# A change to a kernel

A Trainium2 kernel in raw Bass. Each change is traced through the code before it is run; then its result is given, and at the end why.

## The inputs

From the reference program:

~~~python
D_MODEL = 2048
BATCH = 1
SEQ = 256
DEPTH = 2
CHUNK = 64
N_MIXERS = 2
N_ATTN_LAYERS = (DEPTH + 1) // 2
N_GLA_LAYERS = DEPTH // 2
DIFF_HEAD_DIM = 128
DIFF_HEADS = D_MODEL // (2 * DIFF_HEAD_DIM)
Q_BLOCK = 128
GLA_HEADS = 4
GLA_KEY_DIM = D_MODEL // 2
GLA_VAL_DIM = D_MODEL
GLA_DK = GLA_KEY_DIM // GLA_HEADS
GLA_DV = GLA_VAL_DIM // GLA_HEADS
GLA_GATE_RANK = 16
GLA_GATE_TAU = 16.0
D_FF = 4 * D_MODEL
DN_ALPHA = (2.0 * DEPTH) ** 0.25
DN_BETA = (8.0 * DEPTH) ** -0.25
LN_EPS = 1e-5
RMS_EPS = 1e-6
kernel_name = "hybrid_diffattn_gla_deepnorm_encoder"
_drawn_inputs = setup_inputs
def setup_inputs(seed: int = 0) -> dict:
    key = jax.random.key(seed)
    ks = jax.random.split(key, 20)
    D = D_MODEL
    NA, NG = N_ATTN_LAYERS, N_GLA_LAYERS
    def nrm(k, shape, scale):
        return jax.random.normal(k, shape, jnp.float32) * scale
    x = nrm(ks[0], (BATCH, SEQ, D), 1.0)
    qk_cols = 4 * DIFF_HEADS * DIFF_HEAD_DIM
    v_cols = 2 * DIFF_HEADS * DIFF_HEAD_DIM
    attn_w_qkv = jnp.concatenate(
        [nrm(ks[1], (NA, D, qk_cols), D ** -0.5),
         nrm(ks[2], (NA, D, v_cols), D ** -0.5 * DN_BETA)], axis=-1)
    attn_w_o = nrm(ks[3], (NA, v_cols, D), v_cols ** -0.5 * DN_BETA)
    attn_lambda = nrm(ks[4], (NA, 4, DIFF_HEAD_DIM), 0.1)
    attn_subln = 1.0 + nrm(ks[5], (NA, 2 * DIFF_HEAD_DIM), 0.01)
    gla_w_in = jnp.concatenate(
        [nrm(ks[6], (NG, D, 2 * GLA_KEY_DIM), D ** -0.5),
         nrm(ks[7], (NG, D, GLA_VAL_DIM), D ** -0.5 * DN_BETA),
         nrm(ks[8], (NG, D, GLA_VAL_DIM), D ** -0.5),
         nrm(ks[9], (NG, D, GLA_GATE_RANK), D ** -0.5)], axis=-1)
    gla_w_gk2 = nrm(ks[10], (NG, GLA_GATE_RANK, GLA_KEY_DIM), GLA_GATE_RANK ** -0.5)
    gla_b_gk = nrm(ks[11], (NG, GLA_KEY_DIM), 0.01)
    gla_norm = 1.0 + nrm(ks[12], (NG, GLA_DV), 0.01)
    gla_w_o = nrm(ks[13], (NG, GLA_VAL_DIM, D), GLA_VAL_DIM ** -0.5 * DN_BETA)
    mlp_w1 = nrm(ks[14], (DEPTH, D, D_FF), D ** -0.5 * DN_BETA)
    mlp_w2 = nrm(ks[15], (DEPTH, D_FF, D), D_FF ** -0.5 * DN_BETA)
    ln_g = 1.0 + nrm(ks[16], (DEPTH, 2, D), 0.01)
    ln_b = nrm(ks[17], (DEPTH, 2, D), 0.01)
    return {"x": x,
            "attn_w_qkv": attn_w_qkv, "attn_w_o": attn_w_o,
            "attn_lambda": attn_lambda, "attn_subln": attn_subln,
            "gla_w_in": gla_w_in, "gla_w_gk2": gla_w_gk2, "gla_b_gk": gla_b_gk,
            "gla_norm": gla_norm, "gla_w_o": gla_w_o,
            "mlp_w1": mlp_w1, "mlp_w2": mlp_w2,
            "ln_g": ln_g, "ln_b": ln_b}
def setup_inputs(seed=0):
    import zlib
    import numpy as np
    out = dict(_drawn_inputs(seed))
    spreads = {}
    factors = {'attn_subln': 8.0, 'gla_b_gk': 8.0, 'gla_norm': 8.0, 'ln_g': 2.692, 'ln_b': 2.732}
    for name, (base, spread) in spreads.items():
        noise = np.random.default_rng([zlib.crc32(name.encode()), seed]).standard_normal(out[name].shape)
        drawn = base * np.exp(spread * noise) if base else spread * noise
        out[name] = __import__('jax').numpy.asarray(drawn.astype(out[name].dtype))
    for name, factor in factors.items():
        out[name] = (out[name] * factor).astype(out[name].dtype)
    return out
~~~

## The kernel

This version passes the check below. Parts that the changes do not touch are left out, as marked.

~~~python
import math
from contextlib import ExitStack
import concourse.bass as bass
from concourse import mybir
F32 = mybir.dt.float32
F32R = mybir.dt.float32r
ALU = mybir.AluOpType
ACT = mybir.ActivationFunctionType
P = 128
D = 2048
SEQ = 256
TB = SEQ // P
KT = D // P
COLS = 512
TILES = 4
KPT = KT // TILES
QUARTERS = D // COLS
DEPTH = 2
FF = 4 * D
CHUNKS = FF // D
# ... lines 21 to 28 left out
KEY = D // 2
DK = KEY // GLA_HEADS
DKT = DK // P
DV = D // GLA_HEADS
# ... lines 33 to 39 left out
G_MLP = [G_WO + QUARTERS, 0]
G_GLA = G_MLP[0] + 8 * CHUNKS
G_VR = G_GLA + 4
G_GWO = G_VR + 2 * GLA_HEADS
G_MLP[1] = G_GWO + QUARTERS
COLS_MLP = [2 * PAIRS, 2 * PAIRS + 4 * CHUNKS + 4]
COLS_GLA = 2 * PAIRS + 4 * CHUNKS
RES_MLP = [QUARTERS, 2 * QUARTERS + 4 * CHUNKS]
RES_GWO = QUARTERS + 4 * CHUNKS
ROWS_WO = PAIRS
ROWS_MLP = [ROWS_WO + QUARTERS, 0]
ROWS_VR = ROWS_MLP[0] + 4 * CHUNKS
# ... lines 52 to 57 stand in the diff
    with ctx:
        def sb(name, shape, dt=F32):
            return ctx.enter_context(nc.sbuf_tensor(name, shape, dt))
        def sem(name):
# ... lines 62 to 68 stand in the diff
        f_at = nc.sbuf_base
        F_hold = sb("F_hold", [P, f_bytes // 4])
        F = nc.alloc_sbuf_tensor_at("F", [P, KT, 2, SEQ], F32R, offset=f_at)
        G = nc.alloc_sbuf_tensor_at("G", [P, GLA_HEADS, DKT, 4, SEQ], F32, offset=f_at)
        G_QD, G_KI, G_D, G_R = range(4)
        wz_hi = sb("wz_hi", [P, KT, RANK], F32R)
        wz_lo = sb("wz_lo", [P, KT, RANK], F32R)
        work = sb("work", [P, 7168])
        ident = sb("ident", [P, P])
        b_gk = sb("b_gk", [P, KEY // P])
        ln_stats = sb("ln_stats", [P, TB, QUARTERS, 6])
# ... lines 80 to 85 stand in the diff
        inv_sum = sb("inv_sum", [P, 4])
        neg_lam_inv = sb("neg_lam_inv", [P, 2])
        lam_parts = sb("lam_parts", [P, 4])
        neg_lam = sb("neg_lam", [P, 1])
        sq_sum = sb("sq_sum", [P, 2, 2])
        rms_rstd = sb("rms_rstd", [P, 2, 2, 2])
        chunk_decay = sb("chunk_decay", [P, GLA_HEADS * DKT, 2])
        def part(at, *dims):
            n = math.prod(dims)
# ... lines 95 to 100 left out
        ln_gb = part(0, 2, D)
# ... lines 102 to 105 left out
        v_rows = part(2048, TB, COLS)
# ... lines 107 to 132 left out
        ps = ctx.enter_context(nc.psum_tensor("ps", [P, 8, COLS], F32))
        x_loaded = [sem(f"x_loaded{q}") for q in range(QUARTERS)]
        raw_full = [sem(f"raw_full{j}") for j in range(TILES)]
        small_loaded = sem("small_loaded")
        gb_loaded = sem("gb_loaded")
        gk2_loaded = sem("gk2_loaded")
        gain_loaded = sem("gain_loaded")
        out_stored = sem("out_stored")
        consts_ready = sem("consts_ready")
# ... lines 142 to 147 stand in the diff
        res_added = sem("res_added")
        ln_dve = sem("ln_dve")
        ln_var = sem("ln_var")
        ln_pow = sem("ln_pow")
        ln_quarter = sem("ln_quarter")
        ln_turned = sem("ln_turned")
        x_hi = sem("x_hi")
        x_lo = sem("x_lo")
        res_scaled = sem("res_scaled")
# ... lines 157 to 213 left out
        w_1 = [mlp_w1[m].rearrange("(t p) n -> p t n", p=P) for m in range(DEPTH)]
# ... lines 215 to 219 left out
        def place(L, i):
            return (i % TB, i // TB) if L == 0 else (i // QUARTERS, i % QUARTERS)
        block = ctx.enter_context(nc.Block())
        @block.sync
        def _(sp):
            def load_group(g, w, col, row=0):
                for j in range(TILES):
                    sp.wait_ge(lo_ready, 4 * g + j - 3)
                    sp.dma_start(raw[:, j], w[:, bass.ds(row + KPT * j, KPT), bass.ds(col, COLS)]
                                 ).then_inc(raw_full[j], 16)
            for q in range(QUARTERS):
                c = slice(q * COLS, (q + 1) * COLS)
                for t in range(TB):
                    sp.dma_start(res[:, t, c], x_rows[:, t, c]).then_inc(x_loaded[q], 16)
                sp.dma_start(raw[:, q], w_qkv[:, KPT * q:KPT * (q + 1), 0:COLS]).then_inc(raw_full[q], 16)
            load_group(1, w_qkv, D)
            with sp.Fori(0, PAIRS - 1) as c:
                load_group(3 * c + 2, w_qkv, 2 * D + COLS * c)
                load_group(3 * c + 3, w_qkv, COLS * c + COLS)
                load_group(3 * c + 4, w_qkv, COLS * c + (D + COLS))
            load_group(3 * PAIRS - 1, w_qkv, 2 * D + COLS * (PAIRS - 1))
            with sp.Fori(0, QUARTERS) as q:
                load_group(q + G_WO, w_o, COLS * q)
            def load_mlp(m):
                with sp.Fori(0, CHUNKS) as ch:
                    with sp.Fori(0, QUARTERS) as q:
                        load_group(8 * ch + q + G_MLP[m], w_1[m], D * ch + COLS * q)
                    with sp.Fori(0, QUARTERS) as q:
                        load_group(8 * ch + q + (G_MLP[m] + 4), w_2[m], COLS * q, KT * ch)
            load_mlp(0)
            with sp.Fori(0, 4) as q:
                load_group(q + G_GLA, w_in, COLS * q)
            with sp.Fori(0, GLA_HEADS) as h:
                load_group(2 * h + G_VR, w_in, COLS * h + 2 * KEY)
                load_group(2 * h + (G_VR + 1), w_in, COLS * h + (2 * KEY + D))
            with sp.Fori(0, QUARTERS) as q:
                load_group(q + G_GWO, w_go, COLS * q)
            load_mlp(1)
            for i in range(TB * QUARTERS):
                t, q = place(4, i)
                c = slice(q * COLS, (q + 1) * COLS)
                sp.wait_ge(ln_quarter, 8 * 3 + i + 1)
                sp.dma_start(out_rows[:, t, c], res[:, t, c]).then_inc(out_stored, 16)
            sp.wait_ge(out_stored, 16 * TB * QUARTERS)
        @block.gpsimd
        def _(pool):
            def load_gb(layer, i):
                for n, src in enumerate((ln_g, ln_b)):
                    pool.dma_start(ln_gb[:, n, :], src[layer, i].partition_broadcast(P)).then_inc(gb_loaded, 16)
            def scale_residual(L):
                for i in range(TB * QUARTERS):
                    t, q = place(L, i)
# ... lines 272 to 277 stand in the diff
                    pool.tensor_tensor(ln_rstd[:, t, 1:2], ln_rstd[:, t, 0:1], minus_half[:, 0:1],
                                       ALU.pow).then_inc(ln_pow, 1)
            def rms_power(n, hp):
                pool.wait_ge(ms_ready, n + 1)
                pool.tensor_tensor(rms_rstd[:, hp, 1, :], rms_rstd[:, hp, 0, :], minus_half[:, :],
                                   ALU.pow).then_inc(rms_pow, 1)
            def gla_power(h):
                pool.wait_ge(gms_ready, h + 1)
                pool.tensor_tensor(rms_rstd[:, 0, 1, :], rms_rstd[:, 0, 0, :], minus_half[:, :],
# ... lines 287 to 300 left out
            pool.dma_start(wz_raw, w_in[:, :, 2 * KEY + 2 * D:]).then_inc(small_loaded, 16)
            scale_residual(0)
            with pool.Fori(0, PAIRS) as c:
                rms_power(2 * c, 0)
                rms_power(2 * c + 1, 1)
            pool.wait_ge(o_turned, HEADS)
            load_gb(0, 0)
            ln_powers(1)
# ... lines 309 to 314 stand in the diff
            pool.dma_start(w_gk2[0:RANK, :], gla_w_gk2[0]).then_inc(gk2_loaded, 16)
            sm = scan_mask.rearrange("p (c t) -> p c t", t=CHUNK)
            pool.memset(scan_mask, 1.0).then_inc(consts_ready, 1)
            pool.wait_ge(consts_ready, 7)
            pool.memset(sm[:, :, 0:1], 0.0).then_inc(consts_ready, 1)
            def stage_keys(h):
                if not isinstance(h, int) or h:
                    pool.wait_ge(pairs_done, h)
                pool.tensor_copy(part(0, 2048), G[:, bass.ds(h, 1)].rearrange("p h a b c -> p (h a b c)")
# ... lines 324 to 338 left out
            with pool.Fori(0, GLA_HEADS - 1) as h:
                mask_pairs(h)
                stage_keys(h + 1)
                gla_power(h)
                gain_r(h)
            mask_pairs(GLA_HEADS - 1)
            gla_power(GLA_HEADS - 1)
            gain_r(GLA_HEADS - 1)
            pool.wait_ge(go_turned, 2 * GLA_HEADS)
            load_gb(1, 0)
            ln_powers(3)
# ... lines 350 to 355 stand in the diff
            def mm(o, w, m, start, stop):
                return pe.matmul(o, w, m, start=start, stop=stop)
            def rows_pass(g, t, acts, after=None):
                acc = ps[:, 4 * t, :]
                for j in range(TILES):
                    if t == 0:
                        pe.wait_ge(lo_ready, 4 * g + j + 1)
                    for k in range(KPT):
                        a = 4 * j + k
                        first, last = a == 0, a == KT - 1
                        mm(acc, acts[:, a, 0, blk(t)], hi[:, j, k, :], first, False)
                        mm(acc, acts[:, a, 0, blk(t)], lo[:, j, k, :], False, False)
                        m = mm(acc, acts[:, a, 1, blk(t)], hi[:, j, k, :], False, last)
                    if t == 1:
                        m.then_inc(w_used, 1)
                    elif j == TILES - 1:
                        m.then_inc(first_block_done, 1)
                    if after and (t, j) in after:
                        after[t, j]()
            def rows_late(g, acts, ready, bank_free, after=None):
                for t, tiles in ((0, (0, 1, 2)), (1, (0, 1, 2)), (0, (3,)), (1, (3,))):
                    for j in tiles:
                        if j == 0:
                            pe.wait_ge(*bank_free[t])
                        if t == 0:
                            pe.wait_ge(lo_ready, 4 * g + j + 1)
                            pe.wait_ge(*ready(j))
                        acc = ps[:, 4 * t, :]
                        for k in range(KPT):
                            a = 4 * j + k
                            mm(acc, acts[:, a, 0, blk(t)], hi[:, j, k, :], a == 0, False)
                            mm(acc, acts[:, a, 0, blk(t)], lo[:, j, k, :], False, False)
                            m = mm(acc, acts[:, a, 1, blk(t)], hi[:, j, k, :], False, a == KT - 1)
                        if t == 1:
                            m.then_inc(w_used, 1)
                        elif j == TILES - 1:
# ... lines 392 to 400 stand in the diff
                        for i in range(4):
                            acc = ps[:, 4 * par + i, :]
                            if first:
                                mm(acc, hi[:, j, k, blk(i)], acts[:, a, :, :], True, False)
                            m = mm(acc[:, 0:SEQ], lo[:, j, k, blk(i)], acts[:, a, 0, :], False, False)
                            if not first:
                                m = mm(acc, hi[:, j, k, blk(i)], acts[:, a, :, :], False, last)
                        if k == KPT - 1:
                            m.then_inc(w_used, 1)
                        if after and (j, k) in after:
                            after[j, k]()
            def turn_quarter(L, i):
# ... lines 413 to 419 left out
                for b in range(QUARTERS):
                    m = pe.transpose(ps[:, LN_BANKS[i % 3], blk(b)], res[:, t, blk(4 * q + b)], ident[:, :])
                m.then_inc(ln_turned, 1)
            def cols_by_block(g, L, after=None):
                turn = {(0, 1, 3): 4, (0, 3, 0): 5, (1, 0, 1): 6, (1, 1, 1): 7}
                for t in range(TB):
                    for j in range(TILES):
                        if t == 0:
                            pe.wait_ge(hi_ready, 4 * g + j + 1)
                        else:
                            pe.wait_ge(lo_ready, 4 * g + j + 1)
                        pe.wait_ge(x_lo, 8 * L + QUARTERS * t + j + 1)
                        for k in range(KPT):
                            a = 4 * j + k
                            for i in range(4):
                                acc = ps[:, i, :].rearrange("p (s t) -> p s t", s=2)
                                m = mm(acc[:, :, blk(t)], hi[:, j, k, blk(i)], X[:, a, :, blk(t)], t == 0 and a == 0, False)
                                if t:
                                    m = mm(acc[:, 0, :], lo[:, j, k, blk(i)], X[:, a, 0, :], False, a == KT - 1)
                            if t == 1 and k == KPT - 1:
# ... lines 440 to 442 left out
                            if after and (t, j, k) in after:
                                after[t, j, k]()
            def first_group():
                turn = {(0, 0): 2, (0, 1): 3, (1, 0): 4, (1, 1): 5, (2, 0): 6, (2, 1): 7}
                for j in range(TILES):
                    pe.wait_ge(hi_ready, j + 1)
                    pe.wait_ge(x_lo, 2 * j + 2)
                    for k in range(KPT):
                        a = 4 * j + k
                        for i in range(4):
                            mm(ps[:, i, :], hi[:, j, k, blk(i)], X[:, a, :, :], a == 0, False)
                        if (j, k) in turn:
                            turn_quarter(0, turn[j, k])
                    pe.wait_ge(lo_ready, j + 1)
                    for k in range(KPT):
                        a = 4 * j + k
                        for i in range(4):
                            m = mm(ps[:, i, 0:SEQ], lo[:, j, k, blk(i)], X[:, a, 0, :], False, a == KT - 1)
# ... lines 461 to 495 left out
            def v_group(g, c):
                pe.wait_ge(halves_added, 4 * c + 2)
                rows_pass(g, 0, X, {(0, 1): lambda: scores(2 * c, 0, c)})
                pe.wait_ge(halves_added, 4 * c + 4)
                rows_pass(g, 1, X, {(1, 0): lambda: scores(2 * c + 1, 1, c), (1, 1): lambda: turn_mixed(2 * c, 0)})
            first_group()
            pe.wait_ge(x_lo, 8)
            cols_group(1, 1, X)
            with pe.Fori(0, PAIRS - 1) as c:
# ... lines 505 to 508 left out
                cols_group(3 * c + 3, 0, X, {
# ... lines 510 to 514 left out
                cols_group(3 * c + 4, 1, X)
# ... lines 516 to 521 left out
            def out_groups(g0, r0, n, acts):
                with pe.Fori(0, n) as q:
                    pe.wait_ge(res_added, 2 * q + (2 * r0 - 1))
                    rows_pass(q + g0, 0, acts)
                    pe.wait_ge(res_added, 2 * q + 2 * r0)
                    rows_pass(q + g0, 1, acts)
            def last_out_group(g, r, acts, L):
                pe.wait_ge(res_added, 2 * r - 1)
                rows_pass(g, 0, acts)
                pe.wait_ge(res_added, 2 * r)
                if L == 4:
                    rows_pass(g, 1, acts)
                    return
                rows_pass(g, 1, acts, {(1, 1): lambda: (turn_quarter(L, 0), turn_quarter(L, 1)),
# ... lines 536 to 564 stand in the diff
                        rows_pass(8 * ch + q + (g0 + 5), 0, F)
# ... lines 566 to 573 stand in the diff
            mlp(0, 1)
            def gate_inputs():
                pe.wait_ge(x_lo, 24)
                pe.wait_ge(res_added, 2 * RES_GWO)
                z = ps[0:RANK, 4, :]
                for a in range(KT):
                    if a == 0:
                        mm(z, wz_hi[:, a, :], X[:, a, :, :], True, False)
                    m = mm(z[:, 0:SEQ], wz_lo[:, a, :], X[:, a, 0, :], False, False)
                    if a:
                        m = mm(z, wz_hi[:, a, :], X[:, a, :, :], False, a == KT - 1)
# ... lines 585 to 595 left out
            cols_group(G_GLA + 1, 1, X)
            pe.wait_ge(halves_added, 2 * COLS_GLA + 2)
            cols_group(G_GLA + 2, 0, X)
            pe.wait_ge(halves_added, 2 * COLS_GLA + 4)
            cols_group(G_GLA + 3, 1, X)
# ... lines 601 to 620 left out
            def r_group(h):
                pe.wait_ge(v_copied, 2 * h + (2 * PAIRS + 1))
                rows_pass(2 * h + (G_VR + 1), 0, X, {(0, 0): lambda: key_pairs(h), (0, 3): lambda: weigh_gla(h)})
                pe.wait_ge(v_copied, 2 * h + (2 * PAIRS + 2))
                rows_pass(2 * h + (G_VR + 1), 1, X)
            pe.wait_ge(halves_added, 2 * COLS_GLA + 6)
            rows_pass(G_VR, 0, X)
            pe.wait_ge(halves_added, 2 * COLS_GLA + 8)
            rows_pass(G_VR, 1, X)
            with pe.Fori(0, GLA_HEADS - 1) as h:
                r_group(h)
                pe.wait_ge(r_gated, 2 * h + 1)
                rows_pass(2 * h + (G_VR + 2), 0, X, {(0, 3): lambda: turn_gla(h, 0)})
                pe.wait_ge(r_gated, 2 * h + 2)
                rows_pass(2 * h + (G_VR + 2), 1, X, {(1, 0): lambda: turn_gla(h, 1)})
# ... lines 636 to 639 left out
            out_groups(G_GWO + 1, RES_GWO + 1, QUARTERS - 2, F)
# ... lines 641 to 643 left out
        def _(act):
            def split_hi(g, j):
                act.wait_ge(raw_full[j], 16 * g + 16)
                if not isinstance(g, int) or g:
                    act.wait_ge(w_used, 4 * g + j - 3)
                act.activation(hi[:, j], raw[:, j], ACT.Copy).then_inc(hi_ready, 1)
            def split_some(g, n):
                for j in range(n):
                    split_hi(g, j)
            def split_all(g):
                split_some(g, TILES)
            def copy_halves(g, n, par, dst, slots=2, scale=1.0):
                act.wait_ge(w_used, 4 * g + 4)
                for s in range(2):
# ... lines 658 to 662 left out
                    b = 4 * par + 2 * s
                    d = dst if slots == 1 else dst[:, s]
                    act.activation(d, ps[:, b:b + 2, SEQ:], ACT.Copy, scale=scale).then_inc(half_copied, 1)
            def x_hi_quarter(L, i):
                t, q = place(L, i)
                act.wait_ge(ln_turned, 8 * L + i + 1)
                act.activation(X[:, 4 * q:4 * q + 4, 0, blk(t)],
                               ps[:, LN_BANKS[i % 3], :].rearrange("p (b t) -> p b t", t=P),
                               ACT.Copy).then_inc(x_hi, 1)
            for i in range(TB * QUARTERS):
                x_hi_quarter(0, i)
                if i % 2:
                    split_hi(0, i // 2)
            def exps(n, hp):
                act.wait_ge(neg_max_ready, n + 1)
                for s in range(2):
                    for t, (a, b) in enumerate(((0, P), (P, 384))):
# ... lines 680 to 682 left out
            def copy_mixedT(n, hp):
                act.wait_ge(mixed_turned, n + 1)
                act.activation(mixedT[:, hp, :], ps[:, 3 + 4 * hp, 0:384], ACT.Copy).then_inc(mixedT_ready, 1)
# ... lines 686 to 690 left out
            def o_hi_head(n, hp):
                act.wait_ge(o_turned, n + 1)
                act.activation(F[:, bass.ds(2 * n, 2), 0, :],
                               ps[:, 7 - 2 * hp, :].rearrange("p (e t) -> p e t", e=2), ACT.Copy).then_inc(o_hi, 1)
            def copy_v(k, bank_done, dst):
                act.wait_ge(*bank_done)
                act.activation(dst, ps[:, 4 * k, :], ACT.Copy).then_inc(v_copied, 1)
            def v_window(g, c):
                exps(2 * c, 0)
                copy_v(0, (first_block_done, c + 1), v_rows[:, 0, :])
                split_hi(g + 1, 0)
                exps(2 * c + 1, 1)
                copy_mixedT(2 * c, 0)
                split_hi(g + 1, 1)
                copy_v(1, (w_used, 4 * g + 4), v_rows[:, 1, :])
                split_hi(g + 1, 2)
                split_hi(g + 1, 3)
            split_some(1, 3)
            copy_halves(0, 0, 0, qk_half, 1, Q_SCALE)
            act.wait_ge(small_loaded, 64)
            act.activation(wz_hi[:, :, :], wz_raw, ACT.Copy).then_inc(wz_hi_ready, 1)
            act.wait_ge(lam_dots, 2)
            act.activation(lam_parts[:, 2:4], lam_parts[:, 0:2], ACT.Exp).then_inc(lam_exps, 1)
            split_hi(1, 3)
            split_some(2, 3)
            copy_halves(1, 1, 1, qk_half, 1)
            split_hi(2, 3)
            with act.Fori(0, PAIRS - 1) as c:
                v_window(3 * c + 2, c)
                g = 3 * c + 3
                split_hi(g + 1, 0)
                copy_mixedT(2 * c + 1, 1)
                squares(2 * c, 0)
                split_hi(g + 1, 1)
                squares(2 * c + 1, 1)
                split_hi(g + 1, 2)
# ... lines 727 to 729 left out
                split_hi(g + 1, 3)
                split_some(g + 2, 3)
                copy_halves(g + 1, 2 * c + 3, 1, qk_half, 1)
                split_hi(g + 2, 3)
# ... lines 734 to 739 left out
            split_hi(G_WO + 1, 0)
            o_hi_head(2 * c + 1, 1)
            for j in range(1, TILES):
                split_hi(G_WO + 1, j)
            with act.Fori(0, 2) as q:
                split_all(q + (G_WO + 2))
            def ln_window(g, L):
                if L == 4:
                    return
                split_hi(g + 1, 0)
                split_hi(g + 1, 1)
                x_hi_quarter(L, 0)
                x_hi_quarter(L, 1)
                split_hi(g + 1, 2)
                x_hi_quarter(L, 2)
                x_hi_quarter(L, 3)
                split_hi(g + 1, 3)
# ... lines 757 to 783 stand in the diff
            mlp(0, 1)
            split_hi(G_GLA + 1, 0)
            split_hi(G_GLA + 1, 1)
            act.wait_ge(z_done, 1)
            act.activation(z_half[0:RANK, :], ps[0:RANK, 4, SEQ:], ACT.Copy).then_inc(z_half_copied, 1)
            split_hi(G_GLA + 1, 2)
            act.wait_ge(gk_done, 1)
            for i in range(KEY // P):
                a = act.activation(gate[:, i, :], ps[:, 4 + i // 2, (i % 2) * SEQ:(i % 2 + 1) * SEQ],
# ... lines 793 to 797 left out
            act.activation(gk_tmp, gk_tmp, ACT.Exp, scale=-1.0).then_inc(gk_act, 1)
            act.wait_ge(gk_act, 3)
            act.activation(gk_tmp, gk_tmp, ACT.Ln, bias=1.0).then_inc(gk_act, 1)
            split_hi(G_GLA + 1, 3)
            act.wait_ge(scanned, 8)
            Gf = G[:, :, :, :, :].rearrange("p h e k t -> p (h e) k t")
            act.activation(Gf[:, :, G_QD, :], cum, ACT.Exp, scale=1.0 / TAU).then_inc(decays_ready, 1)
            copy_halves(G_GLA, COLS_GLA, 0, gla_half)
            split_some(G_GLA + 2, 3)
            act.activation(Gf[:, :, G_KI, :], cum, ACT.Exp, scale=-1.0 / TAU).then_inc(decays_ready, 1)
            act.wait_ge(to_last_ready, 1)
            act.activation(Gf[:, :, G_D, :].rearrange("p i (b c t) -> p i b c t", b=2, c=2)[:, :, :, 0, :],
                           to_last[:, :, 0::2, :], ACT.Exp, scale=1.0 / TAU).then_inc(decays_ready, 1)
            act.activation(Gf[:, :, G_R, CHUNK:P], to_last[:, :, 1, :], ACT.Exp, scale=1.0 / TAU
                           ).then_inc(decays_ready, 1)
            act.activation(chunk_decay[:, :, :],
                           cum.rearrange("p i (c t) -> p i c t", t=CHUNK)[:, :, 1:3, CHUNK - 1],
                           ACT.Exp, scale=1.0 / TAU).then_inc(decays_ready, 1)
            for u in range(1, 4):
                if u > 1:
                    split_some(G_GLA + 1 + u, 3)
                copy_halves(G_GLA + u, COLS_GLA + u, u % 2, gla_half)
                split_hi(G_GLA + 1 + u, 3)
            def o_hi_gla(h, t):
                act.wait_ge(go_turned, 2 * h + t + 1)
                act.activation(F[:, bass.ds(4 * h, 4), 0, blk(t)],
                               ps[:, 5 + t, :].rearrange("p (e t) -> p e t", t=P), ACT.Copy).then_inc(go_hi, 1)
            def exp_r_block(h, t):
# ... lines 826 to 829 left out
                act.activation(sig, ps[:, 4 * t, :], ACT.Exp, scale=-1.0).then_inc(exp_r, 1)
            def r_window(h, last=False):
                act.wait_ge(pairs_done, h + 1)
                act.activation(pairT, ps[:, 1, 0:384], ACT.Copy).then_inc(pairs_copied, 1)
                exp_r_block(h, 0)
                split_hi(2 * h + (G_VR + 2), 0)
# ... lines 836 to 839 left out
                split_hi(2 * h + (G_VR + 2), 1)
                split_hi(2 * h + (G_VR + 2), 2)
                if last:
                    exp_r_block(h, 1)
                split_hi(2 * h + (G_VR + 2), 3)
# ... lines 845 to 850 left out
            with act.Fori(0, GLA_HEADS - 1) as h:
# ... lines 852 to 862 left out
            with act.Fori(0, 2) as q:
# ... lines 864 to 867 left out
        def _(dve):
            def split_lo(g, j):
                dve.wait_ge(hi_ready, 4 * g + j + 1)
                dve.tensor_tensor(lo[:, j], raw[:, j], hi[:, j].bitcast(F32), ALU.subtract).then_inc(lo_ready, 1)
            def split_some(g, n):
                for j in range(n):
                    split_lo(g, j)
            def split_all(g):
                split_some(g, TILES)
            def x_lo_quarter(L, i):
                t, q = place(L, i)
                dve.wait_ge(x_hi, 8 * L + i + 1)
                dve.tensor_tensor(X[:, 4 * q:4 * q + 4, 1, blk(t)],
                                  ps[:, LN_BANKS[i % 3], :].rearrange("p (b t) -> p b t", t=P),
                                  X[:, 4 * q:4 * q + 4, 0, blk(t)].bitcast(F32), ALU.subtract).then_inc(x_lo, 1)
            def add_residual(t, col, done):
                dve.wait_ge(*done)
                d = res[:, t, bass.ds(col, COLS)]
                dve.tensor_tensor(d, d, ps[:, 4 * t, :], ALU.add).then_inc(res_added, 1)
            for i in range(TB * QUARTERS):
                x_lo_quarter(0, i)
                if i % 2:
                    split_lo(0, i // 2)
            def softmax_max(n, hp):
# ... lines 892 to 895 left out
                for s in range(2):
                    for t, (a, b) in enumerate(((0, P), (P, 384))):
                        i = 2 * s + t
                        dve.tensor_tensor_reduce(probs[:, s, a:b], ps[:, 1 + s, a:b], mask[:, a:b], 1.0, MASKED,
                                                 ALU.add, ALU.max, row_max[:, i:i + 1]).then_inc(maxes, 1)
                dve.wait_ge(maxes, 4 * n + 4)
                dve.tensor_scalar(neg_max[:, :], row_max[:, :], -1.0, None, ALU.mult).then_inc(neg_max_ready, 1)
            def mix_maps(n, hp):
# ... lines 904 to 908 left out
                for t, (a, b) in enumerate(((0, P), (P, 384))):
# ... lines 910 to 914 left out
                for t, (a, b) in enumerate(((0, P), (P, 384))):
                    m = dve.scalar_tensor_tensor(out=mixed[:, a:b], in0=probs[:, 0, a:b], scalar=inv_sum[:, t:t + 1],
                                                 in1=probs[:, 1, a:b], op0=ALU.mult, op1=ALU.add)
                m.then_inc(mixed_ready, 1)
            def normalise(n, hp):
                dve.wait_ge(sq_done, 2 * n + 2)
                dve.tensor_scalar(rms_rstd[:, hp, 0, :], sq_sum[:, hp, :], 1.0 / SEQ, RMS_EPS,
                                  ALU.mult, ALU.add).then_inc(ms_ready, 1)
# ... lines 923 to 927 left out
            def o_lo_head(n, hp):
                dve.wait_ge(o_hi, n + 1)
                dve.tensor_tensor(F[:, bass.ds(2 * n, 2), 1, :],
                                  ps[:, 7 - 2 * hp, :].rearrange("p (e t) -> p e t", e=2),
                                  F[:, bass.ds(2 * n, 2), 0, :].bitcast(F32), ALU.subtract).then_inc(o_lo, 1)
            def add_halves(n, par, dst, scale=None):
                for s in range(2):
                    dve.wait_ge(half_copied, 2 * n + (s + 1))
                    b = 4 * par + 2 * s
                    left = ps[:, b:b + 2, 0:SEQ]
                    if scale is None:
                        dve.tensor_tensor(dst[:, 2 * s:2 * s + 2, :], left, qk_half, ALU.add).then_inc(halves_added, 1)
                    else:
                        dve.scalar_tensor_tensor(out=dst[:, 2 * s:2 * s + 2, :], in0=left, scalar=scale, in1=qk_half,
                                                 op0=ALU.mult, op1=ALU.add).then_inc(halves_added, 1)
            def v_window(g, c):
                softmax_max(2 * c, 0)
                mix_maps(2 * c, 0)
                split_lo(g + 1, 0)
                softmax_max(2 * c + 1, 1)
                mix_maps(2 * c + 1, 1)
                split_lo(g + 1, 1)
                split_lo(g + 1, 2)
                split_lo(g + 1, 3)
            split_some(1, 3)
# ... lines 953 to 955 left out
            for i in range(2):
                dve.tensor_tensor_reduce(lam_rows[:, 2 * i, :], lam_rows[:, 2 * i, :], lam_rows[:, 2 * i + 1, :],
                                         1.0, 0.0, ALU.mult, ALU.add, lam_parts[:, i:i + 1]).then_inc(lam_dots, 1)
# ... lines 959 to 964 left out
            split_lo(1, 3)
            split_some(2, 3)
            add_halves(1, 1, kT)
            split_lo(2, 3)
            with dve.Fori(0, PAIRS - 1) as c:
                v_window(3 * c + 2, c)
                g = 3 * c + 3
                split_lo(g + 1, 0)
                normalise(2 * c, 0)
                split_lo(g + 1, 1)
                normalise(2 * c + 1, 1)
                split_lo(g + 1, 2)
# ... lines 977 to 979 left out
                split_lo(g + 1, 3)
                split_some(g + 2, 3)
                add_halves(2 * c + 3, 1, kT)
                split_lo(g + 2, 3)
# ... lines 984 to 988 left out
            split_lo(G_WO + 1, 0)
            o_lo_head(2 * c + 1, 1)
            split_lo(G_WO + 1, 1)
            def stats_of(t, q, r, static):
                dve.wait_ge(res_added, 2 * r + (t + 1))
                if static:
                    dve.bn_stats(ln_stats[:, t, q, :], res[:, t, q * COLS:(q + 1) * COLS]).then_inc(ln_dve, 1)
                else:
                    dve.bn_stats(ln_stats[:, t, bass.ds(q, 1), :].rearrange("p a b -> p (a b)"),
                                 res[:, t, bass.ds(COLS * q, COLS)]).then_inc(ln_dve, 1)
            def out_window(g, q, r, rows, with_stats, static=False, late=False, split=0):
                if late:
                    for j in range(split, TILES - 1):
                        split_lo(g + 1, j)
                add_residual(0, COLS * q, (first_block_done, rows + 1))
                if with_stats:
                    stats_of(0, q, r, static)
                if late:
                    split_lo(g + 1, 3)
                else:
                    split_all(g + 1)
                add_residual(1, COLS * q, (w_used, 4 * g + 4))
                if with_stats:
                    stats_of(1, q, r, static)
            LN_STEPS = 2 * QUARTERS + TB * (1 + QUARTERS)
            def ln_start(L, t):
# ... lines 1015 to 1018 left out
                dve.tensor_scalar(ln_rstd[:, t, 0:1], ln_mean_var[:, t, 1:2], LN_EPS, None,
                                  ALU.add).then_inc(ln_var, 1)
                dve.wait_ge(gb_loaded, 32 * L)
            def centre(L, t, q):
                c = slice(q * COLS, (q + 1) * COLS)
                dve.scalar_tensor_tensor(out=res[:, t, c], in0=res[:, t, c], scalar=ln_mean_var[:, t, 0:1],
                                         in1=ln_gb[:, 0, c], op0=ALU.subtract, op1=ALU.mult).then_inc(ln_dve, 1)
            def scale(L, t, q):
                c = slice(q * COLS, (q + 1) * COLS)
# ... lines 1028 to 1030 left out
                dve.scalar_tensor_tensor(out=res[:, t, c], in0=res[:, t, c], scalar=ln_rstd[:, t, 1:2],
                                         in1=ln_gb[:, 1, c], op0=ALU.mult, op1=ALU.add).then_inc(ln_quarter, 1)
            def ln_at(L, t):
                return LN_STEPS * (L - 1) + (2 * QUARTERS - 1 + t) + t * (1 + QUARTERS)
            def ln_window(g, r, rows, L):
                q = QUARTERS - 1
                add_residual(0, COLS * q, (first_block_done, rows + 1))
                stats_of(0, q, r, True)
                ln_start(L, 0)
                for f, i in ((centre, 0), (centre, 1), (scale, 0), (centre, 2), (scale, 1), (centre, 3), (scale, 2),
                             (scale, 3)):
                    f(L, 0, i)
                if L < 4:
                    x_lo_quarter(L, 0)
                    x_lo_quarter(L, 1)
                    split_lo(g + 1, 0)
                    x_lo_quarter(L, 2)
                add_residual(1, COLS * q, (w_used, 4 * g + 4))
                stats_of(1, q, r, True)
                ln_start(L, 1)
                for i in range(QUARTERS):
                    centre(L, 1, i)
                    scale(L, 1, i)
                    if L < 4:
                        x_lo_quarter(L, 3 + i)
                        if i > 1:
                            split_lo(g + 1, i - 1)
                if L < 4:
                    x_lo_quarter(L, 7)
                    split_lo(g + 1, 3)
            dve.wait_ge(res_scaled, 8)
            out_window(G_WO, 0, 0, ROWS_WO, True, True, True, 2)
# ... lines 1063 to 1070 stand in the diff
                    b = 4 * par + 2 * s
                    dve.tensor_tensor(mlp_hidden[:, s], ps[:, b:b + 2, 0:SEQ], mlp_half[:, s], ALU.add
                                      ).then_inc(halves_added, 1)
                for s in range(2):
# ... lines 1075 to 1081 stand in the diff
                                      F[:, bass.ds(fk + 2 * s, 2), 0, :].bitcast(F32), ALU.subtract
                                      ).then_inc(f_lo, 1)
# ... lines 1084 to 1102 stand in the diff
                ln_window(g0 + 8 * ch + 7, r0 + 4 * ch + 3, w0 + 4 * ch + 3, L + 1)
            mlp(0, 1)
            split_lo(G_GLA + 1, 0)
            split_lo(G_GLA + 1, 1)
            dve.wait_ge(z_half_copied, 1)
            dve.tensor_tensor(zT[0:RANK, :], ps[0:RANK, 4, 0:SEQ], z_half[0:RANK, :], ALU.add).then_inc(zT_ready, 1)
            split_lo(G_GLA + 1, 2)
            dve.wait_ge(gk_act, 4)
            dve.scalar_tensor_tensor(out=gate, in0=gate, scalar=0.0, in1=gk_tmp, op0=ALU.min, op1=ALU.subtract
# ... lines 1112 to 1114 left out
            for i in range(GLA_HEADS * DKT):
                dve.tensor_tensor_scan(cum[:, i, :], scan_mask, gate[:, i, :], 0.0, ALU.mult, ALU.add
                                       ).then_inc(scanned, 1)
            split_lo(G_GLA + 1, 3)
# ... lines 1119 to 1122 left out
            def gla_q(u):
# ... lines 1124 to 1126 left out
                for s in range(2):
                    dve.wait_ge(half_copied, 2 * n + s + 1)
                    b = 4 * (u % 2) + 2 * s
                    dve.tensor_tensor(gla_qk[:, s], ps[:, b:b + 2, 0:SEQ], gla_half[:, s], ALU.add
# ... lines 1131 to 1137 left out
            def gla_k_sums(u):
# ... lines 1139 to 1142 left out
                for s in range(2):
                    dve.wait_ge(half_copied, 2 * n + s + 1)
                    b = 4 * (u % 2) + 2 * s
                    dve.tensor_tensor(gla_qk[:, s], ps[:, b:b + 2, 0:SEQ], gla_half[:, s], ALU.add
# ... lines 1147 to 1175 left out
            split_some(G_GLA + 2, 3)
            gla_q(1)
            split_lo(G_GLA + 2, 3)
            split_some(G_GLA + 3, 3)
            gla_k_sums(0)
            split_lo(G_GLA + 3, 3)
            gla_k(0)
            split_some(G_GLA + 4, 3)
            gla_k_sums(1)
            split_lo(G_GLA + 4, 3)
            gla_k(1)
            split_all(G_VR + 1)
            def gate_r_block(h, t):
                dve.wait_ge(exp_r, 2 * h + (t + 1))
                dve.tensor_scalar(sig, sig, 1.0, None, ALU.add).then_inc(sig_step, 1)
# ... lines 1191 to 1198 left out
            def r_window(h, last=False):
                gate_r_block(h, 0)
                split_lo(2 * h + (G_VR + 2), 0)
                dve.wait_ge(gsq_done, 2 * h + 2)
                dve.tensor_scalar(rms_rstd[:, 0, 0, :], sq_sum[:, 0, :], 1.0 / DV, RMS_EPS,
                                  ALU.mult, ALU.add).then_inc(gms_ready, 1)
                split_lo(2 * h + (G_VR + 2), 1)
                split_lo(2 * h + (G_VR + 2), 2)
                if not last:
                    split_lo(2 * h + (G_VR + 2), 3)
# ... lines 1209 to 1211 left out
                if last:
                    split_lo(2 * h + (G_VR + 2), 3)
                norm_gla(h, 1)
            def o_lo_gla(h, t):
                dve.wait_ge(go_hi, 2 * h + (t + 1))
                dve.tensor_tensor(F[:, bass.ds(4 * h, 4), 1, blk(t)],
                                  ps[:, 5 + t, :].rearrange("p (e t) -> p e t", t=P),
                                  F[:, bass.ds(4 * h, 4), 0, blk(t)].bitcast(F32), ALU.subtract).then_inc(go_lo, 1)
            with dve.Fori(0, GLA_HEADS - 1) as h:
# ... lines 1221 to 1230 left out
            with dve.Fori(1, QUARTERS - 1) as q:
# ... lines 1232 to 1236 left out
_OUTS = [((1, SEQ, D), "float32")]
def kernel(**inputs):
# ... lines 1239 to 1248 left out
    for i, (shape, dtype) in enumerate(_OUTS):
# ... lines 1250 to 1255 left out
~~~

## The check

Each version is built for the chip and then run in the instruction-level simulator with its race detector on. The run must end, and the outputs must be finite and agree with the reference within bounds. A version can fail by a data race, a semaphore race, a deadlock, NaN or inf, wrong values, a read of memory that it has not written, or a refusal by the build. The simulator fills memory that was never written with NaN and refuses most reads of bytes that still belong to an earlier tile.

## Change 1, to the kernel above

~~~diff
--- before.py
+++ after.py
@@ -52,6 +52,7 @@
 ROWS_GWO = ROWS_VR + 2 * GLA_HEADS
 ROWS_MLP[1] = ROWS_GWO + QUARTERS
 LN_BANKS = (5, 6, 7)
+ADDED = (1, 3)
 def build(nc, x, attn_w_qkv, attn_w_o, attn_lambda, attn_subln, gla_w_in, gla_w_gk2, gla_b_gk,
           gla_norm, gla_w_o, mlp_w1, mlp_w2, ln_g, ln_b, out):
     ctx = ExitStack()
@@ -62,7 +63,9 @@
             return ctx.enter_context(nc.semaphore(name))
         raw = sb("raw", [P, TILES, KPT, COLS])
         hi = sb("hi", [P, TILES, KPT, COLS], F32R)
-        lo = sb("lo", [P, TILES, KPT, COLS], F32R)
+        lo_at = nc.sbuf_base
+        lo_sum = sb("lo_sum", [P, TILES, KPT, COLS])
+        lo = nc.alloc_sbuf_tensor_at("lo", [P, TILES, KPT, COLS], F32R, offset=lo_at)
         X = sb("X", [P, KT, 2, SEQ], F32R)
         res = sb("res", [P, TB, D])
         f_bytes = KT * 2 * SEQ * 4
@@ -80,6 +83,7 @@
         ln_mean_var = sb("ln_mean_var", [P, TB, 2])
         ln_rstd = sb("ln_rstd", [P, TB, 2])
         minus_half = sb("minus_half", [P, 2])
+        added_mark = sb("added_mark", [P, 1])
         row_max = sb("row_max", [P, 4])
         neg_max = sb("neg_max", [P, 4])
         row_sum = sb("row_sum", [P, 4])
@@ -142,6 +146,8 @@
         hi_ready = sem("hi_ready")
         lo_ready = sem("lo_ready")
         w_used = sem("w_used")
+        neg_ready = sem("neg_ready")
+        lo_added = {j: sem(f"lo_added{j}") for j in ADDED}
         first_block_done = sem("first_block_done")
         half_copied = sem("half_copied")
         halves_added = sem("halves_added")
@@ -272,6 +278,13 @@
                     pool.wait_ge(ln_turned, 8 * L + i + 1)
                     r = res[:, t, q * COLS:(q + 1) * COLS]
                     pool.tensor_scalar(r, r, ALPHA, None, ALU.mult).then_inc(res_scaled, 1)
+            def add_tiles(m):
+                with pool.Fori(0, CHUNKS) as ch:
+                    for u in range(1, QUARTERS):
+                        for i, j in enumerate(ADDED):
+                            pool.wait_ge(neg_ready, 6 * ch + (24 * m + 2 * (u - 1) + i + 1))
+                            pool.dma_start(lo_sum[:, j], w_1[m][:, KPT * j:KPT * (j + 1), bass.ds(D * ch + COLS * u, COLS)],
+                                           accum_op=ALU.add).then_inc(lo_added[j], 16)
             def ln_powers(L):
                 for t in range(TB):
                     pool.wait_ge(ln_var, 2 * (L - 1) + t + 1)
@@ -309,6 +322,7 @@
             scale_residual(1)
             pool.wait_ge(ln_quarter, 8)
             load_gb(0, 1)
+            add_tiles(0)
             ln_powers(2)
             scale_residual(2)
             pool.wait_ge(ln_quarter, 16)
@@ -350,6 +364,7 @@
             scale_residual(3)
             pool.wait_ge(ln_quarter, 24)
             load_gb(1, 1)
+            add_tiles(1)
             ln_powers(4)
         @block.tensor
         def _(pe):
@@ -392,9 +407,11 @@
                             m.then_inc(first_block_done, 1)
                         if after and (t, j) in after:
                             after[t, j]()
-            def cols_group(g, par, acts, after=None):
+            def cols_group(g, par, acts, after=None, added=None):
                 for j in range(TILES):
                     pe.wait_ge(lo_ready, 4 * g + j + 1)
+                    if added is not None and j in ADDED:
+                        pe.wait_ge(lo_added[j], added)
                     for k in range(KPT):
                         a = 4 * j + k
                         first, last = a == 0, a == KT - 1
@@ -536,29 +553,29 @@
                                        (1, 2): lambda: turn_quarter(L, 2), (1, 3): lambda: turn_quarter(L, 3)})
             out_groups(G_WO + 1, 1, QUARTERS - 2, F)
             last_out_group(G_WO + 3, 3, F, 1)
-            def up_pair(m, L, g, n, r, first):
+            def up_pair(m, L, g, n, r, p, ch, first=False):
                 pe.wait_ge(res_added, 2 * r - 1)
                 pe.wait_ge(halves_added, 2 * n - 2)
                 if first:
                     cols_by_block(g, L)
                     pe.wait_ge(x_lo, 8 * L + 8)
                 else:
-                    cols_group(g, 0, X)
+                    cols_group(g, 0, X, added=48 * ch + (16 * (3 * CHUNKS * m) + 32) if p else None)
                 pe.wait_ge(res_added, 2 * r)
                 pe.wait_ge(halves_added, 2 * n)
-                cols_group(g + 1, 1, X)
+                cols_group(g + 1, 1, X, added=48 * ch + (16 * (3 * CHUNKS * m) + (48 if p else 16)))
             def down_first(m, ch, g, n, r):
                 rows_late(g, F, lambda j: (f_lo, 8 * ch + (32 * m + 2 * j + 2)),
                           ((halves_added, 2 * n - 2), (halves_added, 2 * n)))
             def mlp(m, L):
                 g0, n0, r0 = G_MLP[m], COLS_MLP[m], RES_MLP[m]
-                up_pair(m, L, g0, n0, r0, True)
-                up_pair(m, L, g0 + 2, n0 + 2, r0, False)
+                up_pair(m, L, g0, n0, r0, 0, 0, True)
+                up_pair(m, L, g0 + 2, n0 + 2, r0, 1, 0)
                 down_first(m, 0, g0 + 4, n0 + 4, r0)
                 out_groups(g0 + 5, r0 + 1, 3, F)
                 with pe.Fori(1, CHUNKS - 1) as ch:
-                    with pe.Fori(0, 2) as p:
-                        up_pair(m, L, 8 * ch + 2 * p + g0, 4 * ch + 2 * p + n0, 4 * ch + r0, False)
+                    for p in range(2):
+                        up_pair(m, L, 8 * ch + (2 * p + g0), 4 * ch + (2 * p + n0), 4 * ch + r0, p, ch)
                     down_first(m, ch, 8 * ch + (g0 + 4), 4 * ch + (n0 + 4), 4 * ch + r0)
                     with pe.Fori(0, 3) as q:
                         pe.wait_ge(res_added, 8 * ch + 2 * q + (2 * r0 + 1))
@@ -566,8 +583,8 @@
                         pe.wait_ge(res_added, 8 * ch + 2 * q + (2 * r0 + 2))
                         rows_pass(8 * ch + q + (g0 + 5), 1, F)
                 ch = CHUNKS - 1
-                with pe.Fori(0, 2) as p:
-                    up_pair(m, L, 2 * p + (g0 + 8 * ch), 2 * p + (n0 + 4 * ch), r0 + 4 * ch, False)
+                for p in range(2):
+                    up_pair(m, L, 2 * p + (g0 + 8 * ch), 2 * p + (n0 + 4 * ch), r0 + 4 * ch, p, ch)
                 down_first(m, ch, g0 + 8 * ch + 4, n0 + 4 * ch + 4, r0 + 4 * ch)
                 out_groups(g0 + 8 * ch + 5, r0 + 4 * ch + 1, 2, F)
                 last_out_group(g0 + 8 * ch + 7, r0 + 4 * ch + 3, F, L + 1)
@@ -757,27 +774,34 @@
                 for i in range(QUARTERS, TB * QUARTERS):
                     x_hi_quarter(L, i)
             ln_window(G_WO + 3, 1)
-            def up_window(g, n, par, k, fk):
-                split_some(g + 1, 3)
+            def negate_hi(j):
+                act.activation(lo[:, j], raw[:, j], ACT.Copy, scale=-1.0).then_inc(neg_ready, 1)
+            def up_window(g, n, par, k, fk, added):
+                for j in range(3):
+                    split_hi(g + 1, j)
+                    if added and j in ADDED:
+                        negate_hi(j)
                 copy_halves(g, n, par, mlp_half)
                 split_hi(g + 1, 3)
+                if added:
+                    negate_hi(3)
                 for s in range(2):
                     act.wait_ge(squared, k + (s + 1))
                     act.activation(F[:, bass.ds(fk + 2 * s, 2), 0, :], mlp_hidden[:, s], ACT.Copy).then_inc(f_hi, 1)
             def mlp(m, L):
                 g0, n0 = G_MLP[m], COLS_MLP[m]
                 with act.Fori(0, CHUNKS - 1) as ch:
-                    with act.Fori(0, 2) as p:
+                    for p in range(2):
                         for e in range(2):
-                            up_window(8 * ch + 2 * p + (g0 + e), 4 * ch + 2 * p + (n0 + e), e,
-                                      8 * ch + 4 * p + (32 * m + 2 * e), 8 * p + 4 * e)
+                            up_window(8 * ch + (2 * p + g0 + e), 4 * ch + (2 * p + n0 + e), e,
+                                      8 * ch + (4 * p + 32 * m + 2 * e), 8 * p + 4 * e, 2 * p + e < 3)
                     with act.Fori(0, 4) as q:
                         split_all(8 * ch + q + (g0 + 5))
                 ch = CHUNKS - 1
-                with act.Fori(0, 2) as p:
+                for p in range(2):
                     for e in range(2):
                         up_window(2 * p + (g0 + e + 8 * ch), 2 * p + (n0 + e + 4 * ch), e,
-                                  4 * p + (32 * m + 2 * e + 8 * ch), 8 * p + 4 * e)
+                                  4 * p + (32 * m + 2 * e + 8 * ch), 8 * p + 4 * e, 2 * p + e < 3)
                 with act.Fori(0, 3) as q:
                     split_all(q + (g0 + 8 * ch + 5))
                 ln_window(g0 + 8 * ch + 7, L + 1)
@@ -1063,8 +1087,15 @@
             with dve.Fori(1, QUARTERS - 1) as q:
                 out_window(q + G_WO, q, q, q + ROWS_WO, True)
             ln_window(G_WO + 3, 3, ROWS_WO + 3, 1)
-            def up_window(g, n, par, k, fk):
-                split_some(g + 1, 3)
+            def pass_added(n):
+                dve.wait_ge(neg_ready, n)
+                dve.memset(added_mark[:, :], 0.0).then_inc(lo_ready, 1)
+            def up_window(g, n, par, k, fk, added=None):
+                for j in range(3):
+                    if added is not None and j in ADDED:
+                        pass_added(added + 1)
+                    else:
+                        split_lo(g + 1, j)
                 dve.wait_ge(lo_ready, 4 * g + 7)
                 for s in range(2):
                     dve.wait_ge(half_copied, 2 * n + (s + 1))
@@ -1075,7 +1106,10 @@
                     dve.wait_ge(halves_added, 2 * n + (s + 1))
                     dve.scalar_tensor_tensor(out=mlp_hidden[:, s], in0=mlp_hidden[:, s], scalar=0.0,
                                              in1=mlp_hidden[:, s], op0=ALU.max, op1=ALU.mult).then_inc(squared, 1)
-                split_lo(g + 1, 3)
+                if added is not None:
+                    pass_added(added + 2)
+                else:
+                    split_lo(g + 1, 3)
                 for s in range(2):
                     dve.wait_ge(f_hi, k + (s + 1))
                     dve.tensor_tensor(F[:, bass.ds(fk + 2 * s, 2), 1, :], mlp_hidden[:, s],
@@ -1084,19 +1118,23 @@
             def mlp(m, L):
                 g0, n0, r0, w0 = G_MLP[m], COLS_MLP[m], RES_MLP[m], ROWS_MLP[m]
                 with dve.Fori(0, CHUNKS - 1) as ch:
-                    with dve.Fori(0, 2) as p:
+                    for p in range(2):
                         for e in range(2):
-                            up_window(8 * ch + 2 * p + (g0 + e), 4 * ch + 2 * p + (n0 + e), e,
-                                      8 * ch + 4 * p + (32 * m + 2 * e), 8 * p + 4 * e)
+                            u = 2 * p + e
+                            up_window(8 * ch + (2 * p + g0 + e), 4 * ch + (2 * p + n0 + e), e,
+                                      8 * ch + (4 * p + 32 * m + 2 * e), 8 * p + 4 * e,
+                                      6 * ch + (24 * m + 2 * u) if u < 3 else None)
                     dve.wait_ge(res_scaled, 8 * (L + 1))
                     out_window(8 * ch + (g0 + 4), 0, 4 * ch + r0, 4 * ch + w0, False, True, True)
                     with dve.Fori(1, QUARTERS) as q:
                         out_window(8 * ch + q + (g0 + 4), q, 4 * ch + q + r0, 4 * ch + q + w0, False)
                 ch = CHUNKS - 1
-                with dve.Fori(0, 2) as p:
+                for p in range(2):
                     for e in range(2):
+                        u = 2 * p + e
                         up_window(2 * p + (g0 + e + 8 * ch), 2 * p + (n0 + e + 4 * ch), e,
-                                  4 * p + (32 * m + 2 * e + 8 * ch), 8 * p + 4 * e)
+                                  4 * p + (32 * m + 2 * e + 8 * ch), 8 * p + 4 * e,
+                                  6 * ch + 24 * m + 2 * u if u < 3 else None)
                 out_window(g0 + 8 * ch + 4, 0, r0 + 4 * ch, w0 + 4 * ch, True, True, True)
                 with dve.Fori(1, QUARTERS - 1) as q:
                     out_window(q + (g0 + 8 * ch + 4), q, q + (r0 + 4 * ch), q + (w0 + 4 * ch), True)
~~~

### Trace

1. The hunks in order.
- `ADDED = (1, 3)` names two of the four weight tiles.
- `lo_sum` (F32) reserves the bytes and `lo` (F32R) is placed at the same offset. `added_mark` is a new `[P, 1]` tensor.
- New semaphores: `neg_ready`, `lo_added[1]`, `lo_added[3]`.
- Pool gets `add_tiles(m)`, accumulating DMAs from `w_1` into `lo_sum[:, j]`, called after `load_gb(0, 1)` and `load_gb(1, 1)`.
- PE: `cols_group` gets an `added` wait; `up_pair` computes it; the `p` loops become Python loops.
- ACT: `negate_hi(j)` writes `lo[:, j]` from `raw[:, j]` with scale -1.
- DVE: `pass_added(n)` waits for `neg_ready`, clears `added_mark`, and increments `lo_ready` in place of `split_lo`.

2. Does the arithmetic give the right low part? `negate_hi` reads `raw`, not `hi`, which could cancel the weight to zero. The output `lo` is F32R, exactly like `hi` in `split_hi`, so the write rounds to the same magnitude with opposite sign. The DMA then adds full `w`, giving w - hi through the F32 name. That residual is short in mantissa, as the old `lo` was. Values are right.

3. Operands and space. The accumulating DMA is issued from GpSimd, and the Trainium skill's DMA page ties accumulate to SWDGE. Source and destination are both fp32, so there is no cast; both have shape [128, 4, 512], with partitions in dim 0. The space sum stands near the limit: raw, hi, lo, X and F_hold are 5 x 32768 = 163840; res 16384; wz pair 2 x 16 x 16 x 4 = 2048 if RANK is 16; work 28672; ident 512. That is 211456. The small tensors printed add roughly 500 bytes. Usable space is about 208 KiB = 212992, and the one new tensor is 4 bytes. It fits.

4. `neg_ready` counts. ACT negates tiles 1 and 3 in windows u = 0, 1, 2, giving 6 per chunk and 24 per MLP. For m=0, ch=0 Pool waits 1,2 / 3,4 / 5,6. DVE has `added` = 0, 2, 4 and waits 1,2 / 3,4 / 5,6. For ch=2 both start at 13. For m=1, ch=3, the last is 18+24+4+2 = 48 on both, which is the total ACT gives. They agree.

5. `lo_added` counts. Each tile gets 16 per added group. PE waits for none on group 0, then 16, 32, 48 on chunk 0. For ch=1: 64, 80, 96. For m=1, ch=3: 144+192+48 = 384 = 16 x 24. They agree. Could two DMAs in flight share one semaphore? The next DMA on tile j needs a later `negate_hi`, which follows `split_hi`'s `w_used` wait. PE only reached that increment after the earlier `lo_added` count, so no mixed count exists.

6. Is `lo[:, j]` free when ACT writes it? For group g+1, `split_hi` waits `w_used >= 4g+j+1`, so PE is done with tile j of group g. Negate follows on the same engine. The DMA waits on `neg_ready`, and PE on `lo_added`. When window u=3 returns to `split_lo` for the `w_2` group, DVE waits on `hi_ready`, behind `w_used`, behind `lo_added`. Ordered.

7. Is `raw[:, j]` reloaded under the negate? SP waits on `lo_ready`; its increment now comes from the memset after `neg_ready`. The negate has completed. PE's read of `hi[:, j]` also goes through this chain, with the hi copy earlier on ACT's FIFO and the negate completing after it. `mix_maps` already increments only on the last of two writes, so this form is in use.

8. Deadlock? Pool enters `add_tiles(0)` after `scale_residual(1)`, which DVE needs (`res_scaled`) for the down windows. `ln_powers(2)` is needed only by the ln_window at the end, after all 24 negates. The last negate precedes it on ACT. PE group 1 waits on tile 1's DMA, whose negate needs only group 0 tile 1 to be used. No cycle shows.

9. Loop conversions. With ch=1, p=1, e=0, `8*ch + (2*p+g0+e)` is g0+10 as before; k is 8+4 plus 32m. F slots `8*p+4*e` are 0, 4, 8, 12. Unchanged.

10. The remaining new access is `dve.memset(added_mark[:, :], 0.0)`, executed repeatedly over the same four bytes per partition. Are consecutive ones ordered? Take relative g=0. Window 0: the j=1 memset brings `lo_ready` to 6 and the split of j=2 brings 7. `dve.wait_ge(lo_ready, 4 * g + 7)` then passes at 7, so the j=1 memset is complete before the j=3 memset, which brings 8. That pair is ordered.

11. Window 1 has g=1. After the j=3 memset (8), DVE runs two f_lo subtractions, `split_lo(2, 0)` (9), then the j=1 memset (10). Its waits in between are `f_hi`, `hi_ready >= 9` and `neg_ready >= 3`. The wait for `lo_ready >= 11` comes only after the second memset. Does another engine carry the value 8 back? `f_hi` comes from ACT after `squared`, which DVE raised before the memset. `hi_ready` 9 needs `w_used >= 5` and raw group 2 tile 0, for which SP waited `lo_ready >= 5`. `neg_ready` 3 needs `w_used >= 6` and raw tile 1, for which SP waited `lo_ready >= 6`. PE at `w_used` 6 has waited for `lo_ready` 6. None reaches 8. The two writes of `added_mark` have no semaphore between them; the same holds from window 1 to window 2, in every chunk.

12. Does that matter on one engine? The Trainium skill's VectorE page describes a strict FIFO and says DRAIN does not make a same-engine read-after-write safe; it does not say for write-after-write. Both writes store 0.0, so no value can go wrong. The race detector is another matter. The printed `dve.wait_ge(lo_ready, 4 * g + 7)` stands before `mlp_hidden` is rewritten. ACT's reads of it are already covered by `f_hi`, leaving DVE's own f_lo reads to be ordered. Pool likewise waits `consts_ready` 7 between its two memsets of `scan_mask`. The kernel orders same-engine hazards by semaphore, and `added_mark` lacks that.

13. Weighing. Values, counts, tile reuse and space close. The riskiest data access, the accumulating DMA onto `lo_sum`, is closed by `pool.wait_ge(neg_ready, ...)` and `pe.wait_ge(lo_added[j], added)`. The one open place is the repeated memset of `added_mark`, unordered in the first chunk on every schedule. Whether it fails depends on the detector counting same-queue overwrites, which the kernel's own waits suggest. The forecast is a reported data race there, with a real chance that the version passes.

Verdict before the run: it fails with a data race (chance of passing: 45 in 100).

### Result

The version read memory that it had not written, or went out of bounds.

~~~text
RuntimeError: Attempt to read data for sbuf tensor lo_sum (id: 8) accessed memory that's potentially conflicting with
  - lo_49 (line 68, 
~~~

## Trying a fix

The message, cut after "line 68,", refuses a read through `lo_sum` (id 8) of bytes that belong to `lo_49`, very likely the `lo` placed by `alloc_sbuf_tensor_at`. `negate_hi` writes `lo[:, j]`; after `neg_ready`, `add_tiles` accumulates into `lo_sum[:, j]`, so the DMA reads its destination through the other tensor. The change's `lo_sum[:, j]` destination sets it off. A repair needs one owner from negation to matmul: a float32 bitcast of `lo` gives that and keeps full `w`. `F` and `G` do not show this pattern: `F_hold` only reserves bytes. The refusal came before step 11's unordered pair of `added_mark` memsets; a wait for all earlier `lo_ready` increments, `4 * g + 5`, also orders those.

~~~diff
--- before.py
+++ after.py
@@ -64,7 +64,5 @@
         raw = sb("raw", [P, TILES, KPT, COLS])
         hi = sb("hi", [P, TILES, KPT, COLS], F32R)
-        lo_at = nc.sbuf_base
-        lo_sum = sb("lo_sum", [P, TILES, KPT, COLS])
-        lo = nc.alloc_sbuf_tensor_at("lo", [P, TILES, KPT, COLS], F32R, offset=lo_at)
+        lo = sb("lo", [P, TILES, KPT, COLS], F32R)
         X = sb("X", [P, KT, 2, SEQ], F32R)
         res = sb("res", [P, TB, D])
@@ -284,5 +282,5 @@
                         for i, j in enumerate(ADDED):
                             pool.wait_ge(neg_ready, 6 * ch + (24 * m + 2 * (u - 1) + i + 1))
-                            pool.dma_start(lo_sum[:, j], w_1[m][:, KPT * j:KPT * (j + 1), bass.ds(D * ch + COLS * u, COLS)],
+                            pool.dma_start(lo[:, j].bitcast(F32), w_1[m][:, KPT * j:KPT * (j + 1), bass.ds(D * ch + COLS * u, COLS)],
                                            accum_op=ALU.add).then_inc(lo_added[j], 16)
             def ln_powers(L):
@@ -1094,4 +1092,5 @@
                 for j in range(3):
                     if added is not None and j in ADDED:
+                        dve.wait_ge(lo_ready, 4 * g + 5)
                         pass_added(added + 1)
                     else:
~~~

One tensor now owns the negation, the accumulate and the matmul read, so the refusal should go. The added wait counts only increments that DVE has already issued, hence it cannot deadlock, and it completes the previous `added_mark` write. Space does not grow. The main risk is the build: it may demand that every producer of an F32R matmul operand write F32R, while this DMA writes float32. Numeric differences and hidden ordering faults remain smaller risks. Chance of passing: 52 in 100.

The patched version was refused by the build.

~~~text
DOES NOT COMPILE: [INTERNAL_ERROR] [NCC_INLA001] Unhandled exception with message: === BIR verification failed ===
Reason: Instruction output is consumed by FP32r matmult I-995 but is not rounded to FP32r
Instruction: I-752
Opcode: DMACopy
Instruction Source: (DMACopy: I-752)Source Kernel "kernel:"File "kernel.py",line 284
Output index: 0
Argument AP:
Access Pattern: [[8192,128],[512,4],[1,512]]
Offset: 2048
Memory Location: {lo}@SB<0,82048>(128x32768)#Internal DebugInfo: <lo||[128, 4, 4, 512]>
~~~

### A second try, on top of the first

The first cause is not contradicted, but the patch fell short: the build stopped before simulation. The message names `DMACopy` I-752, line 284, output `lo`, offset 2048 = one tile of 4 x 512: the accumulate into `lo[:, 1].bitcast(F32)`. Its F32 output is consumed by FP32r matmul I-995 unrounded; the first try's bitcast made this visible. An engine must round the finished sum. `raw[:, j]` is F32, feeds no matmul, and SP reloads it only after `lo_ready`. There ACT can put `-hi`, after waiting for its own `hi_ready`, and the DMA can add `w`. DVE then waits for `8 * added + 16` (16, 32, 48 in chunk 0, as on PE) and writes F32R `lo`, replacing the `added_mark` memset and its ordering wait.

~~~diff
--- before.py
+++ after.py
@@ -82,5 +82,4 @@
         ln_rstd = sb("ln_rstd", [P, TB, 2])
         minus_half = sb("minus_half", [P, 2])
-        added_mark = sb("added_mark", [P, 1])
         row_max = sb("row_max", [P, 4])
         neg_max = sb("neg_max", [P, 4])
@@ -282,5 +281,5 @@
                         for i, j in enumerate(ADDED):
                             pool.wait_ge(neg_ready, 6 * ch + (24 * m + 2 * (u - 1) + i + 1))
-                            pool.dma_start(lo[:, j].bitcast(F32), w_1[m][:, KPT * j:KPT * (j + 1), bass.ds(D * ch + COLS * u, COLS)],
+                            pool.dma_start(raw[:, j], w_1[m][:, KPT * j:KPT * (j + 1), bass.ds(D * ch + COLS * u, COLS)],
                                            accum_op=ALU.add).then_inc(lo_added[j], 16)
             def ln_powers(L):
@@ -773,15 +772,16 @@
                     x_hi_quarter(L, i)
             ln_window(G_WO + 3, 1)
-            def negate_hi(j):
-                act.activation(lo[:, j], raw[:, j], ACT.Copy, scale=-1.0).then_inc(neg_ready, 1)
+            def negate_hi(g, j):
+                act.wait_ge(hi_ready, 4 * g + j + 1)
+                act.activation(raw[:, j], hi[:, j].bitcast(F32), ACT.Copy, scale=-1.0).then_inc(neg_ready, 1)
             def up_window(g, n, par, k, fk, added):
                 for j in range(3):
                     split_hi(g + 1, j)
                     if added and j in ADDED:
-                        negate_hi(j)
+                        negate_hi(g + 1, j)
                 copy_halves(g, n, par, mlp_half)
                 split_hi(g + 1, 3)
                 if added:
-                    negate_hi(3)
+                    negate_hi(g + 1, 3)
                 for s in range(2):
                     act.wait_ge(squared, k + (s + 1))
@@ -1086,12 +1086,11 @@
                 out_window(q + G_WO, q, q, q + ROWS_WO, True)
             ln_window(G_WO + 3, 3, ROWS_WO + 3, 1)
-            def pass_added(n):
-                dve.wait_ge(neg_ready, n)
-                dve.memset(added_mark[:, :], 0.0).then_inc(lo_ready, 1)
+            def pass_added(j, added):
+                dve.wait_ge(lo_added[j], 8 * added + 16)
+                dve.tensor_scalar(lo[:, j], raw[:, j], 1.0, None, ALU.mult).then_inc(lo_ready, 1)
             def up_window(g, n, par, k, fk, added=None):
                 for j in range(3):
                     if added is not None and j in ADDED:
-                        dve.wait_ge(lo_ready, 4 * g + 5)
-                        pass_added(added + 1)
+                        pass_added(j, added)
                     else:
                         split_lo(g + 1, j)
@@ -1107,5 +1106,5 @@
                                              in1=mlp_hidden[:, s], op0=ALU.max, op1=ALU.mult).then_inc(squared, 1)
                 if added is not None:
-                    pass_added(added + 2)
+                    pass_added(3, added)
                 else:
                     split_lo(g + 1, 3)
~~~

Every producer of `lo` now writes F32R, and the sum is formed in F32 before rounding. Reload of `raw` follows DVE's read through `lo_ready`; `lo` is free because the negation follows `w_used`. DVE now waits for Pool's DMA, but `ln_window` has already consumed all eight turned quarters, so Pool should reach `add_tiles` without DVE's later windows. Left-out Pool waits and race-detector ordering remain the risks; space does not grow. Chance of passing: 79 in 100.

The patched version passed the check.

The run confirms that ownership, rounding and the left-out Pool waits close; it was not run on a chip. The patch cures both faults. It gives up part of the change: DVE again passes over each added tile, after the DMA, where the change had left it only the memset of `added_mark`. `pe.wait_ge(lo_added[j], added)` is now redundant behind `lo_ready`. "An engine must round the finished sum" is too strong: the message asks only that the output be rounded to FP32r. "A repair needs one owner from negation to matmul" is too strong as well: the patch that passed negates and sums in `raw` and multiplies from `lo`, and each tensor has its own bytes.

## Why change 1 failed

The deciding rule stands in the check's statement: most reads of bytes that still belong to an earlier tile are refused. It reaches this DMA because an accumulate reads its destination before writing it, as the Trainium skill's DMA page says. Before the change `lo` was one tensor, written and read under one name.

The runs showed a second fault. For the writes in this kernel, as the message puts it, the build requires what an FP32r matmul consumes to be written rounded to FP32r. The change's accumulate wrote a float32 sum, and its second name kept the build from connecting that write with the matmul. `split_lo` had met the rule by writing `lo` as F32R.

On a chip the two names are the same address, both four bytes wide, and the DMA waits for the negation's completion, so the ownership fault would do no harm there (not run). What the unrounded sum would do there was not run either.

The trace in hindsight. Step 2 went wrong at "The DMA then adds full `w`, giving w - hi through the F32 name." It assumed that a value written as `lo` may be read as `lo_sum`, and its next sentence took a residual "short in mantissa" as enough for an F32R operand, where the build asks how the producer writes it. Step 3 checked engine, dtype and shape, but not who had written the destination; equal float32 on both sides was itself the open point. Step 13 called the accumulate closed by semaphores, which order accesses but change neither ownership nor rounding; so its "one open place" was not the only one.

Steps 10 and 11 count correctly: no wait for `lo_ready` at 8 stands between window 0's j=3 memset and window 1's j=1 memset. Whether the detector reports that pair was not shown: the first run stopped earlier, the first try was not simulated, and the patched version has no `added_mark`. Step 12 cites the wrong page for the strict FIFO; the FIFO itself holds. The counts in steps 4 and 5 and the sum in step 3 stand.

To carry over. When a change lays two SBUF tensors on one address, check for every read that the bytes were last written under the same tensor name, and count an accumulating DMA as a read of its destination. A semaphore between the write and the read does not satisfy that check. Then check that every write whose output an FP32r matmul consumes is rounded to FP32r.
